# A change to a kernel

A Trainium2 kernel in raw Bass. Each change is traced through the code before it is run; then its result is given, and at the end why.

## The inputs

From the reference program:

~~~python
D_MODEL = 1024
BATCH = 1
SEQ = 512
DEPTH = 2
CHUNK = 64
Q_BLOCK = 128
MEM_LEN = 256
MLA_HEADS = 8
QK_NOPE_DIM = 64
QK_ROPE_DIM = 32
V_HEAD_DIM = 64
Q_LORA_RANK = 256
KV_LORA_RANK = 256
MLA_WIDTH = MLA_HEADS * V_HEAD_DIM
CONV_WIDTH = D_MODEL - MLA_WIDTH
CONV_TAPS = 31
IN_COLS = Q_LORA_RANK + KV_LORA_RANK + QK_ROPE_DIM + 2 * CONV_WIDTH
XA_HEADS = 4
XA_HEAD_DIM = D_MODEL // XA_HEADS
FFN_HIDDEN = ((8 * D_MODEL + 3 * 256 - 1) // (3 * 256)) * 256
ALPHA = (2.0 * DEPTH) ** 0.25
BETA = (8.0 * DEPTH) ** -0.25
ROPE_BASE = 10000.0
LN_EPS = 1e-5
RMS_EPS = 1e-6
DEPTH_2 = 1
HEAD_DIM = 64
ATTN_PAIRS = ((128, 1), (512, 4), (2048, 16))
ATTN_GROUPS = 3
ATTN_HEADS_PER_GROUP = 8
ATTN_BLOCK = 64
ROPE_THETA = 10000.0
RET_HEADS = 8
RET_QK_DIM = 64
RET_V_DIM = 128
RET_CHUNK = 128
MOE_GROUPS = 8
MOE_EXPERTS_PER_GROUP = 8
MOE_N_EXPERTS = MOE_GROUPS * MOE_EXPERTS_PER_GROUP
MOE_TOP_K = 2
MOE_HIDDEN = 512
MOE_BLOCK = 128
NORM_EPS = 1e-6
def setup_inputs(seed=0):
    out = dict(first_inputs(seed))
    for name, value in second_inputs(seed + 1).items():
        if name != "x":
            out[name + "_2"] = value
    return out
def setup_inputs(seed=0):
    import zlib
    import numpy as np
    out = dict(_drawn_inputs(seed))
    spreads = {}
    factors = {'mix_b_in': 4.368,
     'mla_q_norm': 8.0,
     'mla_kv_norm': 8.0,
     'conv_dw_b': 3.391,
     'conv_norm_g': 4.239,
     'conv_norm_b': 5.552,
     'norm_mix_w_2': 2.918,
     'b_branch_gate_2': 8.0,
     'ret_gn_w_2': 5.31,
     'norm_moe_w_2': 2.952,
     'moe_b_group_2': 6.906,
     'moe_b_expert_2': 7.187,
     'norm_final_w_2': 2.786}
    for name, (base, spread) in spreads.items():
        noise = np.random.default_rng([zlib.crc32(name.encode()), seed]).standard_normal(out[name].shape)
        drawn = base * np.exp(spread * noise) if base else spread * noise
        out[name] = jnp.asarray(drawn.astype(out[name].dtype))
    for name, factor in factors.items():
        out[name] = (out[name] * factor).astype(out[name].dtype)
    return out
~~~

## The kernel

This version passes the check below. Parts that the changes do not touch are left out, as marked.

~~~python
from contextlib import ExitStack, nullcontext
import numpy as np
import concourse.bass as bass
from concourse import mybir
F32 = mybir.dt.float32
F32R = mybir.dt.float32r
I32 = mybir.dt.int32
BF16 = mybir.dt.bfloat16
F16 = mybir.dt.float16
ALU = mybir.AluOpType
ACT = mybir.ActivationFunctionType
AX = mybir.AxisListType
P = 128
S = 512
NT = S // P
D = 1024
KD = D // P
DEPTH = 2
BANK = 512
MEM = 256
MT = MEM // P
HEADS, NOPE, ROPE, VDIM = 8, 64, 32, 64
# ... lines 23 to 26 left out
TAPS = 31
PAD = TAPS - 1
XH = 4
XHD = D // XH
# ... lines 31 to 36 left out
AH, AHD, NG = 8, 64, 3
DIL = 4
WINDOWS = ((128, 1), (512, 4), (2048, 16))
RH, RQK, RV = 8, 64, 128
GROUPS, PER_GROUP = 8, 8
EXPERTS = GROUPS * PER_GROUP
EH = 512
CAP = 64
# ... lines 45 to 49 left out
FAR = 1024.0
VCOLS = NG * P
PC_LAYER = 1 + 2 * CT + 4 + CT * TAPS + 3 * CT
PC_KR, PC_UA, PC_UG, PC_QN, PC_W = 0, 1, 1 + CT, 1 + 2 * CT, 5 + 2 * CT
# ... lines 54 to 65 left out
    def then_inc(self, semaphore, by):
        return self
class Lane:
# ... lines 69 to 73 left out
    def wait_ge(self, semaphore, value):
        if value and self.seen.get(semaphore, 0) < value:
            self.seen[semaphore] = value
            if self.engine is not None:
                self.engine.wait_ge(self.net.handles[semaphore], value)
    def tick(self, *mark):
        semaphore = f"{self.stage}_{self.name}_done"
        self.count += 1
        self.latest = (semaphore, self.count)
        self.net.note(mark, self.latest)
        return self.net.handles.get(semaphore), 1
    def lands(self, semaphore, *mark):
        self.net.landed[semaphore] = self.net.landed.get(semaphore, 0) + 16
        self.net.note(mark, (semaphore, self.net.landed[semaphore]))
        return self.net.handles.get(semaphore), 16
# ... lines 89 to 92 left out
    def matmul(self, *a, **k):
        return self.engine.matmul(*a, **k) if self.engine is not None else Nothing()
    def transpose(self, *a, **k):
        return self.engine.transpose(*a, **k) if self.engine is not None else Nothing()
    def activation(self, *a, **k):
        return self.engine.activation(*a, **k) if self.engine is not None else Nothing()
# ... lines 99 to 102 left out
    def tensor_tensor(self, *a, **k):
        return self.engine.tensor_tensor(*a, **k) if self.engine is not None else Nothing()
    def scalar_tensor_tensor(self, *a, **k):
        return self.engine.scalar_tensor_tensor(*a, **k) if self.engine is not None else Nothing()
    def tensor_tensor_reduce(self, *a, **k):
        return self.engine.tensor_tensor_reduce(*a, **k) if self.engine is not None else Nothing()
    def tensor_tensor_scan(self, *a, **k):
        return self.engine.tensor_tensor_scan(*a, **k) if self.engine is not None else Nothing()
# ... lines 111 to 120 left out
    def dma_start(self, *a, **k):
        return self.engine.dma_start(*a, **k) if self.engine is not None else Nothing()
# ... lines 123 to 128 left out
class Banks:
    def __init__(self, net):
        self.net, self.free = net, [(n, None) for n in range(8)]
    def take(self, e, *product):
        n, mark = self.free.pop(0)
# ... lines 134 to 139 left out
class Net:
# ... lines 141 to 153 left out
    def at(self, *mark):
        return self.marks.get(mark, (None, 0)) if self.counting else self.marks[mark]
    def bank(self, *product):
        return self.psum[self.bank_of[product]] if product in self.bank_of or not self.counting else self.psum[0]
    def semaphores(self):
        for stage in STAGES:
            for lane in LANES:
                if any(v[0] == f"{stage}_{lane}_done" for v in self.marks.values()):
                    self.semaphore(f"{stage}_{lane}_done")
        for name in self.landed:
            self.semaphore(name)
    def semaphore(self, name):
# ... lines 166 to 169 left out
        at = (self.nc.sbuf_base + 31) // 32 * 32
# ... lines 171 to 174 left out
    def rounded(self, x):
        return bass.AP(self.twins[x.tensor.name], x.offset, x.ap)
    def carve_from(self, offset):
        self.taken = offset
    def carve(self, name, *free, parts=P, dt=F32, twin=False):
        n = int(np.prod(free))
        words = -(-(n if dt in (F32, I32) else (n + 1) // 2) // 8) * 8
        at = self.work_at + 4 * self.taken
        self.taken += words
        assert self.taken <= WORK, self.taken / 256
        t = self.nc.alloc_sbuf_tensor_at(name, [parts, n], dt, offset=at)
        if twin:
            self.twins[t.name] = self.nc.alloc_sbuf_tensor_at(f"{name}_rounded", [parts, n], F32R, offset=at)
        v = t[:, :]
        if len(free) == 2:
            v = v.rearrange("p (a b) -> p a b", a=free[0])
        if len(free) == 3:
            v = v.rearrange("p (a b c) -> p a b c", a=free[0], b=free[1])
        if len(free) == 4:
            v = v.rearrange("p (a b c d) -> p a b c d", a=free[0], b=free[1], c=free[2])
        return v
    def memory(self):
# ... lines 197 to 218 left out
        self.xT = self.sb_twin("xT", [P, KD, S])
# ... lines 220 to 223 left out
        carve, carve_from = self.carve, self.carve_from
# ... lines 225 to 300 left out
        self.ks = [carve(f"ks{j}", NG, S) for j in range(2)]
# ... lines 302 to 343 left out
        self.mT = carve("mT", KD, S, twin=True)
        carve_from(merge_tail)
        self.mT_low = carve("mT_low", KD, S, twin=True)
        self.merge_gates = [carve(f"merge_gates{j}", S) for j in range(4)]
        assert self.taken <= XT_LOW_AT
        W = GROUPS + EXPERTS
        carve_from(ret_at)
        self.hn_low, self.hn_high = carve("hn_low", NT, D, twin=True), carve("hn_high", NT, D, twin=True)
# ... lines 352 to 358 stand in the diff
        self.down8, self.iota64 = carve("down8", 8), carve("iota64", EXPERTS)
        self.logits = carve("logits", NT, W)
# ... lines 361 to 364 left out
        self.extra, self.ends = (carve(n, EXPERTS) for n in ("extra", "ends"))
        self.first_local = carve("first_local", NT, 2)
# ... lines 367 to 373 left out
        self.chosen = [carve(f"chosen{j}", NT, 2, CAP, twin=True) for j in range(2)]
# ... lines 375 to 382 left out
        self.rank, self.wide = (carve(n, NT, EXPERTS) for n in ("rank", "wide"))
# ... lines 384 to 390 stand in the diff
        self.xeT = [carve(f"xeT{j}", KD, 2, CAP) for j in range(2)]
# ... lines 392 to 451 left out
        for half in range(2):
# ... lines 453 to 455 left out
        for half in range(2):
# ... lines 457 to 463 left out
        for half in range(2):
# ... lines 465 to 497 left out
    def load_piece(self, e, n):
        name, slot, marks = self.slots[n]
        w = self.plan[n][1]
        for mark in marks:
            e.wait_ge(*self.at(*mark))
        if n == self.up_pieces[EXPERTS - 1]["moe_w3_2"][0]:
            rows = KD // 2
# ... lines 505 to 509 left out
    def load_first_reused(self, e, n):
        halves = []
        for piece in (n, n + 1):
            name, _, marks = self.slots[piece]
            to, w, rows = self.expert_piece(piece), self.plan[piece][1], self.piece_rows(piece) // 2
            halves.append((piece, f"piece_{name}_landed", marks, to, w, rows))
        e.wait_ge(*self.at("half_used", 0))
        for piece, landed, _, to, w, rows in halves:
            e.dma_start(to[:, 0:rows, :], w[:, 0:rows, :]).then_inc(*e.lands(landed, "half_landed", piece))
        for piece, landed, marks, to, w, rows in halves:
# ... lines 520 to 523 left out
        before = -1 if n == self.early else self.split_rank[n] - 3
# ... lines 525 to 566 left out
    def product(self, e, out, lhs, rhs, kt, first=True, last=True):
        for k in range(kt):
# ... lines 569 to 574 left out
            for n, (x, y) in enumerate(terms):
                ins = e.matmul(out, x, y, start=(first and k == 0 and n == 0),
                               stop=(last and k == kt - 1 and n == len(terms) - 1))
        return ins
    def transposes(self, e, bank, blocks, width=P, lo=0):
        for j, block in enumerate(blocks):
            ins = e.transpose(bank[:, j * width:(j + 1) * width], block, self.ident[lo:lo + width, lo:lo + width])
# ... lines 582 to 585 left out
        at = slice(half * S // 2, (half + 1) * S // 2)
        return lambda k: (self.xT[:, k, at], self.xT_low[:, k, at])
    def two_by_halves_pe(self, e, n, banks, key, marks):
        for half in range(2):
            for c in range(2):
# ... lines 591 to 594 left out
                ins = self.product(e, banks[c][:, half * S // 2:(half + 1) * S // 2], self.piece_cols(n, c * P, P),
# ... lines 596 to 607 left out
    def open_transposes(self, e, bank, blocks):
        for j, block in enumerate(blocks):
            ins = e.matmul(bank[:, j * P:(j + 1) * P], block, self.ident[:, :], is_transpose=True, start=(j == 0),
# ... lines 611 to 620 left out
    def rows_to_T_act(self, e, key, i, dst, parts=(0, 4)):
        for b in parts:
            src = self.bank(key, i, b)[:, :].rearrange("p (j c) -> p j c", j=4)
            e.wait_ge(*self.at(key, "turned", i, b))
            self.high_of(e, dst[:, b:b + 4, i * P:(i + 1) * P], src).then_inc(*e.tick(key, "high", i, b))
    def rows_to_T_dve(self, e, key, i, dst, low, parts=(0, 4)):
        for b in parts:
            src = self.bank(key, i, b)[:, :].rearrange("p (j c) -> p j c", j=4)
# ... lines 629 to 666 left out
    def out_tile_pe(self, e, key, kt, lhs, lhs_ready, half, k0, n, i):
        rows = self.piece_rows(n)
        last = k0 + rows == kt
        bank = self.psum[self.bank_of[key, half, i]] if k0 else self.banks.take(e, key, half, i)
# ... lines 671 to 673 left out
        self.product(e, bank[:, :], lambda k: lhs(k0 + k, i), self.piece_cols(n, 0, BANK), rows,
                     first=(k0 == 0), last=last).then_inc(*e.tick(key, "sum", half, i, k0))
# ... lines 676 to 680 left out
        for half in range(2):
# ... lines 682 to 711 left out
    def project_out_dve(self, e, key, label, kt, scale, normed, x_from, after=None, begun=0, late=0):
        pieces = 2 * len(range(0, kt, SLOT // BANK))
        first = max(pieces // 2, 3 if normed else 0)
# ... lines 715 to 757 left out
        for name, dst, src in (("pos", self.pos_i, a["positions"][0].partition_broadcast(P)),
                               ("freq", self.freq, a["c_freq"]), ("cols", self.cols[:, :], a["cols"]),
                               ("swap_q", self.swap_q[:, :], a["c_swap_q"]), ("mask_q", self.mask_q, a["c_mask_q"])):
# ... lines 761 to 849 left out
        bank = self.banks.take(e, "q_turn", layer, g)
# ... lines 851 to 857 left out
        bank = self.banks.take(e, "q_swap", layer, g)
# ... lines 859 to 863 left out
        bank = self.banks.take(e, "q", layer, h // 2)
# ... lines 865 to 868 left out
        bank = self.banks.take(e, "k", layer, h // 2)
# ... lines 870 to 885 left out
        rows = slice(h % 2 * NOPE, (h % 2 + 1) * NOPE)
# ... lines 887 to 898 left out
        rows = slice(h % 4 * ROPE, (h % 4 + 1) * ROPE)
# ... lines 900 to 915 left out
        l, banks, at = layer, self.banks, self.at
# ... lines 917 to 961 left out
        bank = banks.take(e, "kr_swap", l)
# ... lines 963 to 1035 left out
        bank = self.banks.take(e, "zT", layer, i)
# ... lines 1037 to 1098 left out
        l, at = layer, self.at
# ... lines 1100 to 1188 left out
        l, at = layer, self.at
# ... lines 1190 to 1276 left out
        bank = self.bank("zT", layer, i)
# ... lines 1278 to 1317 left out
        l, banks, at = layer, self.banks, self.at
# ... lines 1319 to 1397 left out
        l, at, a = layer, self.at, self.a
# ... lines 1399 to 1442 left out
        l, at = layer, self.at
# ... lines 1444 to 1535 left out
        for half in range(2):
# ... lines 1537 to 1590 left out
        l, at, a = layer, self.at, self.a
# ... lines 1592 to 1625 left out
        l, at = layer, self.at
# ... lines 1627 to 1669 left out
        for mark in ready:
# ... lines 1671 to 1695 left out
        bank = self.bank("a_qk", pair, n)
# ... lines 1697 to 1713 left out
        half, part, label = n // 4, n % 2, "retention gate"
# ... lines 1715 to 1748 left out
        bank, x = self.banks.take(e, "a_v", pair, n), self.x_tile(n)
# ... lines 1750 to 1762 left out
        half, label = n // 4, "retention gate"
# ... lines 1764 to 1864 left out
        bank = self.banks.take(e, "apT", n, 2)
# ... lines 1866 to 1870 left out
        bank = self.banks.take(e, "ay", pair) if r == 0 else self.bank("ay", pair)
# ... lines 1872 to 1887 left out
        a, at = self.a, self.at
# ... lines 1889 to 1918 left out
        at = 4 * ((2 * n + hh) % 4)
# ... lines 1920 to 1979 left out
        for half in range(2):
# ... lines 1981 to 1996 left out
        bank = self.banks.take(e, "rs", h, j)
# ... lines 1998 to 2005 left out
        banks, at = self.banks, self.at
# ... lines 2007 to 2036 left out
        bank = self.banks.take(e, label, c4)
# ... lines 2038 to 2048 left out
        for name, dst, src in (("ahead", self.ahead, a["c_ahead"]), ("behind", self.behind, a["c_behind"]),
                               ("cos", self.cos_r, a["c_cos_a"]),
                               ("sin", self.sin_r, a["c_sin_a"]),
                               ("decays", self.root[:, 0:2, :], a["decays"].partition_broadcast(P))):
            e.dma_start(dst, src).then_inc(*e.lands("side_loads", "r_tables", name))
        self.load_norm(e, "ret_norm", a["ret_gn_w_2"][0], None, "ffn1b", "normed", NT - 1)
    def retention_act(self, e):
        e.begin("retention")
        at = self.at
# ... lines 2058 to 2074 left out
        for half in range(2):
# ... lines 2076 to 2084 left out
        for half in range(2):
# ... lines 2086 to 2094 left out
        for h in range(RH):
# ... lines 2096 to 2098 left out
            for i in range(NT):
                dst = self.head_rows(i, h)
# ... lines 2101 to 2141 left out
        at = (NT - 1 - j) * P
# ... lines 2143 to 2148 left out
    def retention_dve(self, e):
        e.begin("retention")
        at = self.at
# ... lines 2152 to 2191 left out
        for half in range(2):
            rows = self.y_ret[half]
# ... lines 2194 to 2205 left out
        for h in range(RH):
# ... lines 2207 to 2224 left out
            for i in range(NT):
                dst = self.head_rows(i, h)
# ... lines 2227 to 2232 left out
    def retention_pool(self, e):
        e.begin("retention")
        e.dma_start(self.slot_table.rearrange("(b c) o -> b (c o)", c=CAP),
                    self.a["c_no_row"].rearrange("(b c) o -> b (c o)", c=CAP)).then_inc(*e.lands("no_rows", "no_rows"))
# ... lines 2237 to 2252 left out
    def merge_pe(self, e):
        e.begin("merge")
        banks, at = self.banks, self.at
        y_of = {"attention": (lambda k: (self.y_attT[:, k, :], self.y_attT_low[k]), NT, [("ay_split", pair) for pair in range(4)]),
                "retention": (lambda k: (self.y_retT[:, k, :], self.y_retT_low[:, k, :]), KD, self.x_marks("y_retT"))}
        for c0, branch in self.merge_groups():
# ... lines 2259 to 2271 left out
            for c in (c0, c0 + 1):
                bank = banks.take(e, "m_branch", branch, c)
                e.wait_ge(*self.piece_ready(n))
                for mark in ready:
                    e.wait_ge(*at(*mark))
# ... lines 2277 to 2290 left out
        at = self.at
# ... lines 2292 to 2315 left out
        at = self.at
# ... lines 2317 to 2340 left out
                self.hn_split_dve(e, 0)
        self.project_out_dve(e, "merge_out", "mixer out", KD, 1.0, False, lambda i: ("ffn1b", "normed", i), normed)
# ... lines 2343 to 2373 stand in the diff
            ins = e.transpose(bank[:, 0:P], self.ident[:, :], self.ident[:, :])
        ins.then_inc(*e.tick("pe", key))
        self.banks.give((key,), "pe", key)
# ... lines 2377 to 2383 stand in the diff
    def rows_to_T_pe_f32(self, e, i):
        for b in (0, 4):
            bank = self.banks.take(e, "hnT", i, b)
            e.wait_ge(*self.at("moe_norm", "rms", i))
            self.transposes(e, bank, [self.hn_low[:, i, (b + j) * P:(b + j + 1) * P] for j in range(4)]).then_inc(
                *e.tick("pe", "hnT", i, b))
            self.banks.give(("hnT", i, b), "hnT", i, b)
    def router_act(self, e):
        e.begin("router")
        a, at = self.a, self.at
        e.wait_ge(*at("m_sum", KD - 1))
        for name, dst, src in (("tri", self.tri, a["c_tri"]),
                               ("w", self.router_w, a["router_w"].rearrange("(p t) n -> p t n", p=P)),
                               ("b", self.router_b, a["router_b"].partition_broadcast(P)),
# ... lines 2398 to 2406 stand in the diff
        self.hn_turned_act(e, NT - 1)
# ... lines 2408 to 2410 left out
    def hn_split_dve(self, e, i):
        e.wait_ge(*self.at("pe", "hnT", i, 4))
        e.wait_ge(*self.at("hn_high", i))
        self.low_of(e, self.hn_low[:, i, :], self.hn_low[:, i, :], self.hn_high[:, i, :]).then_inc(*e.tick("hn_split", i))
    def hn_turned_act(self, e, i):
        for b in (0, 4):
            e.wait_ge(*self.at("pe", "hnT", i, b))
            e.activation(self.xT[:, b:b + 4, i * P:(i + 1) * P],
                         self.bank("hnT", i, b)[:, :].rearrange("p (j c) -> p j c", j=4), ACT.Copy).then_inc(
                *e.tick("hnT", i, b))
    def router_pool(self, e):
# ... lines 2422 to 2424 left out
        e.memset(self.ones, 1.0).then_inc(*e.tick("ones"))
        for i in range(NT):
            self.root_pool(e, i, 1, "moe_norm", i)
    def first_best(self, e, out, scores, best):
# ... lines 2429 to 2433 left out
        e.tensor_tensor(self.t8, scores, best.unsqueeze(2).broadcast_to([P, NT, 8]), ALU.is_equal).then_inc(*e.tick())
# ... lines 2435 to 2439 left out
        e.tensor_tensor(out, down, top.unsqueeze(2).broadcast_to([P, NT, 8]), ALU.is_equal).then_inc(*e.tick())
    def row(self, x, n):
        return x.unsqueeze(1).broadcast_to([P, NT, n])
    def router_dve(self, e):
        e.begin("router")
        at = self.at
        W = GROUPS + EXPERTS
        logits, oh_g, ohs, wide = self.logits, self.oh_g, self.ohs, self.wide
        gmax, m1, m2 = self.v4[0], self.v4[3], self.v4[4]
        e.wait_ge(*at("router_tables", "iota"))
        e.tensor_copy(self.spread_room(self.slot_order), self.spread(self.iota64)).then_inc(*e.tick())
        e.wait_ge(*e.own())
        e.tensor_scalar(self.from_far, self.slot_order, -1.0, FAR, ALU.mult, ALU.add).then_inc(*e.tick())
        for i in range(1, NT):
            self.hn_split_dve(e, i)
        e.wait_ge(*at("pe", "router"))
        e.tensor_tensor(logits, self.bank("router")[:, 0:NT * W].rearrange("p (i w) -> p i w", i=NT),
                        self.row(self.router_b, W), ALU.add).then_inc(*e.tick("logits"))
        self.first_best(e, oh_g, logits[:, :, 0:GROUPS], gmax)
        e.wait_ge(*e.own())
        e.tensor_tensor(wide.rearrange("p i (e g) -> p i e g", e=PER_GROUP),
                        logits[:, :, GROUPS:].rearrange("p i (g e) -> p i e g", g=GROUPS),
                        oh_g.unsqueeze(2).broadcast_to([P, NT, PER_GROUP, GROUPS]), ALU.mult).then_inc(*e.tick())
# ... lines 2463 to 2469 left out
        self.first_best(e, ohs[1], s8, m2)
# ... lines 2471 to 2486 stand in the diff
        return slots.rearrange("p (a d b) -> p d b a", a=4, d=2)
    def spread_room(self, columns):
        return columns.rearrange("p (d b a) -> p d b a", d=2, b=8)
    def ranked_dve(self, e):
        rank, gmax, m1, m2, d_ = self.rank, self.v4[0], self.v4[3], self.v4[4], self.v4[5]
        e.tensor_tensor(self.g8, self.logits[:, :, 0:GROUPS], gmax.unsqueeze(2).broadcast_to([P, NT, 8]),
                        ALU.subtract).then_inc(*e.tick("g8"))
        e.tensor_tensor(d_, m2, m1, ALU.subtract).then_inc(*e.tick("apart"))
        e.tensor_copy(rank.rearrange("p i e -> p (i e)"), self.bank("rank")[:, 0:NT * EXPERTS]).then_inc(
            *e.tick("rank_copied"))
    def counts_dve(self, e):
        at = self.at
        ends, extra = self.ends, self.extra
        count = self.bank("count")[:, 0:EXPERTS]
        e.wait_ge(*at("pe", "count"))
        e.tensor_scalar(extra, count, float(CAP), None, ALU.is_gt).then_inc(*e.tick())
        for m in range(2, S // CAP):
            e.wait_ge(*e.own())
# ... lines 2505 to 2512 stand in the diff
        e.tensor_tensor(self.e15, ends.unsqueeze(1).broadcast_to([P, MORE, EXPERTS]),
                        self.iota64[:, 0:MORE].unsqueeze(2).broadcast_to([P, MORE, EXPERTS]), ALU.is_le).then_inc(*e.tick())
        e.wait_ge(*e.own())
        e.tensor_reduce(self.more_f[:, 0:MORE], self.e15, AX.X, ALU.add).then_inc(*e.tick())
        e.wait_ge(*e.own())
        e.tensor_scalar(self.more_f[:, 0:MORE], self.more_f[:, 0:MORE], float(EXPERTS - 1), None, ALU.min).then_inc(*e.tick())
        e.wait_ge(*e.own())
        e.tensor_copy(self.more_f[:, MORE:MORE + 1], ends[:, EXPERTS - 1:EXPERTS]).then_inc(*e.tick())
        e.wait_ge(*e.own())
        e.tensor_copy(self.more_i, self.more_f).then_inc(*e.tick("more"))
    def gates_dve(self, e):
        at = self.at
# ... lines 2525 to 2542 left out
    def picks_dve(self, e, n):
        pick = self.picks[n]
        e.wait_ge(*e.own())
        e.tensor_tensor(pick.rearrange("p i (g e) -> p i g e", g=GROUPS),
                        self.oh_g.unsqueeze(3).broadcast_to([P, NT, GROUPS, PER_GROUP]),
                        self.ohs[n].unsqueeze(2).broadcast_to([P, NT, GROUPS, PER_GROUP]), ALU.mult).then_inc(*e.tick())
        self.picked_dve(e, self.v4[7 + 2 * n], n, self.rank)
        self.picked_dve(e, self.v4[8 + 2 * n], n, self.row(self.iota64, EXPERTS))
    def slots_dve(self, e, n):
        rk, ex, bg, fl = self.v4[7 + 2 * n], self.v4[8 + 2 * n], self.v4[11], self.v4[12]
        self.picked_dve(e, bg, n, self.row(self.begins, EXPERTS))
        e.wait_ge(*e.own())
        e.tensor_scalar(fl, rk, float(CAP), None, ALU.is_ge).then_inc(*e.tick())
        e.wait_ge(*e.own())
        e.scalar_tensor_tensor(out=bg, in0=bg, scalar=float(EXPERTS - 1), in1=ex, op0=ALU.add,
                               op1=ALU.subtract).then_inc(*e.tick())
        e.wait_ge(*e.own())
        e.tensor_tensor(bg, bg, fl, ALU.mult).then_inc(*e.tick())
        e.wait_ge(*e.own())
        e.tensor_tensor(bg, bg, ex, ALU.add).then_inc(*e.tick())
        e.wait_ge(*e.own())
        e.scalar_tensor_tensor(out=self.slot_f[n], in0=bg, scalar=float(CAP), in1=rk, op0=ALU.mult,
# ... lines 2565 to 2578 stand in the diff
                                   start=(i == 0 and part == 0), stop=(i == NT - 1 and part == 1))
            ins.then_inc(*e.tick("pe", "rows", q, half))
            self.banks.give(("rows", q, half), "rows", q, half)
    def rows_T_pe(self, e, q):
        for half in range(2):
            bank = self.banks.take(e, "xeT", q, half)
            e.wait_ge(*self.at("rows", q, half))
            self.transposes(e, bank, [self.rows[:, half * BANK + j * P:half * BANK + (j + 1) * P] for j in range(4)]
                            ).then_inc(*e.tick("pe", "xeT", q, half))
            self.banks.give(("xeT", q, half), "xeT", q, half)
    def hidden_pe(self, e, n, wg, wu):
        self.banks.take(e, "hidden", n)
        for half in range(2):
# ... lines 2592 to 2597 left out
    def hidden_sum_pe(self, e, n, wg, wu, ks):
        bank, x = self.bank("hidden", n), self.xeT[n // 2 % 2]
        for k in ks:
            for part, w in ((0, wg), (1, wu)):
                ins = e.matmul(bank[part * CAP:(part + 1) * CAP, :], x[:, k, n % 2, :], w(k),
                               start=(k == 0), stop=(k == KD - 1))
        if ks[-1] < KD - 1:
            return ins.then_inc(*e.tick())
        ins.then_inc(*e.tick("pe", "hidden", n))
        self.banks.give(("hidden", n), "hidden", n)
    def hidden_T_pe(self, e, n):
        bank = self.banks.take(e, "ehidT", n)
        e.wait_ge(*self.at("hidden", n))
        self.transposes(e, bank, [self.hids[n % 2][:, j * P:(j + 1) * P] for j in range(EH // P)], CAP, CAP).then_inc(
            *e.tick("pe", "ehidT", n))
        self.banks.give(("ehidT", n), "ehidT", n)
    def out_pe(self, e, n, wd):
        bank, hT = self.banks.take(e, "out", n), self.ehidT[n % 2]
        e.wait_ge(*self.at("ehidT", n))
        for k in range(EH // P):
            for half in range(2):
                ins = e.matmul(bank[half * CAP:(half + 1) * CAP, :], hT[:, k, :],
                               wd[:, k, half * BANK:(half + 1) * BANK], start=(k == 0), stop=(k == EH // P - 1))
        ins.then_inc(*e.tick("pe", "out", n))
# ... lines 2622 to 2624 left out
    def upper(self, pieces):
        views = [self.expert_piece(p) for p in pieces]
        rows = KD // len(views)
        return lambda k: views[k // rows][:, k % rows, :]
    def experts_pe(self, e):
# ... lines 2630 to 2633 left out
        p01, p2h0, h12, memory = self.pair_slots
# ... lines 2635 to 2640 left out
        self.add_slot("12", h12, high[1], high[2])
        self.add_slot("xT", self.xT[:, :, :].rearrange("p k s -> p (k s)"), ("pe", "router"))
# ... lines 2643 to 2667 stand in the diff
        self.upper_pe(e, last - 1)
        self.last_upper_pe(e, last)
        self.lower_pe(e, last - 1)
        self.hidden_T_pe(e, last)
        self.lower_pe(e, last)
# ... lines 2673 to 2676 left out
        for half in range(2):
# ... lines 2678 to 2686 left out
    def slot_index_pe(self, e):
        bank = self.banks.take(e, "slot_index")
        e.wait_ge(*self.at("slot_rows"))
        e.transpose(bank[:, 0:BLOCKS], self.slot_rows.rearrange("b h c -> b (h c)"), self.ident[0:BLOCKS, 0:BLOCKS]).then_inc(
            *e.tick("pe", "slot_index"))
        self.banks.give(("slot_index",), "slot_index")
    def upper_pe(self, e, ex):
        gate, up = self.up_pieces[ex]["moe_w1_2"], self.up_pieces[ex]["moe_w3_2"]
        for piece in gate + up:
            e.wait_ge(*self.at("landed", piece))
        self.hidden_pe(e, ex, self.upper(gate), self.upper(up))
        for piece in gate + up:
            self.release(e, piece)
    def lower_pe(self, e, ex):
        d = self.down_pieces[ex]
# ... lines 2702 to 2709 stand in the diff
    def silu_act(self, e, n):
        e.wait_ge(*self.at("pe", "hidden", n))
        if n >= 2:
            e.wait_ge(*self.at("hidden", n - 2))
        e.activation(self.silus[n % 2], self.bank("hidden", n)[0:CAP, :], ACT.Silu).then_inc(*e.tick("e_silu", n))
    def hidden_T_act(self, e, n):
        e.wait_ge(*self.at("pe", "ehidT", n))
        e.activation(self.ehidT[n % 2].rearrange("p a b -> p (a b)"), self.bank("ehidT", n)[:, 0:4 * CAP],
                     ACT.Copy).then_inc(*e.tick("ehidT", n))
    def out_act(self, e, n):
        e.wait_ge(*self.at("pe", "out", n))
        if n >= OUTS:
            e.wait_ge(*self.at("stored", n - OUTS))
        else:
            e.wait_ge(*self.at("slots", 1))
        e.activation(self.outs[n % OUTS], self.bank("out", n)[:, :], ACT.Copy).then_inc(*e.tick("out", n))
    def out_pool(self, e, n, semaphore):
# ... lines 2727 to 2729 left out
        e.indirect_dma_start(out=self.y_rows[:, :], in_=self.outs[n % OUTS], in_offset=None,
                             out_offset=bass.IndirectOffsetOnAxis(ap=self.slot_index[:, n:n + 1], axis=0),
                             bounds_check=2 * 2 * S - 1, oob_is_err=False).then_inc(
            *e.lands(f"{semaphore}{n % OUTS}", "stored", n))
    def experts_pool(self, e):
        e.begin("experts")
        e.wait_ge(*self.at("no_rows"))
        e.wait_ge(*self.at("router_tables", "iota"))
# ... lines 2738 to 2744 left out
        for at in range(2 * NT):
# ... lines 2746 to 2755 left out
        e.activation(self.v4[5], self.v4[5], ACT.Exp).then_inc(*e.tick("apart_exp"))
    def experts_act(self, e):
# ... lines 2758 to 2776 stand in the diff
        self.silu_act(e, last - 1)
        self.hidden_T_act(e, last - 1)
        self.silu_act(e, last)
        self.hidden_T_act(e, last)
        self.out_act(e, last - 1)
        self.out_act(e, last)
    def rows_T_dve(self, e, q):
        for half in range(2):
            e.wait_ge(*self.at("pe", "xeT", q, half))
            e.tensor_copy(self.xeT[q % 2][:, 4 * half:4 * half + 4, :, :].rearrange("p a b c -> p (a b c)"),
                          self.bank("xeT", q, half)[:, :]).then_inc(*e.tick("xeT", q, half))
    def hidden_dve(self, e, n):
        e.wait_ge(*self.at("e_silu", n))
        if n >= 2:
            e.wait_ge(*self.at("pe", "ehidT", n - 2))
        out = self.hids[n % 2].rearrange("p (t a) -> p t a", t=EH // P)
        silu, up = (v.rearrange("p (a t) -> p t a", t=EH // P)
                    for v in (self.silus[n % 2], self.bank("hidden", n)[CAP:2 * CAP, :]))
        e.tensor_tensor(out, silu, up, ALU.mult).then_inc(
            *e.tick("hidden", n))
    def slot_index_dve(self, e):
        e.wait_ge(*self.at("slot_table"))
        for half in range(2):
            e.tensor_scalar(self.spread_room(self.slot_rows[:, half, :]), self.spread(self.slots_in), float(half), None,
                            ALU.add).then_inc(*(e.tick("slot_rows") if half else e.tick()))
        e.wait_ge(*self.at("pe", "slot_index"))
# ... lines 2803 to 2831 stand in the diff
        for j in range(MORE):
            n = EXPERTS + j
            if j % 2 == 0:
                self.gather_pe(e, n // 2)
                self.rows_T_pe(e, n // 2)
# ... lines 2837 to 2849 left out
    def more_dve(self, e):
        e.begin("more")
        for j in range(MORE):
            n = EXPERTS + j
            if j % 2 == 0:
                self.more_chosen_dve(e, n)
                self.rows_T_dve(e, n // 2)
            self.hidden_dve(e, n)
    def chosen_dve(self, e, q, local):
        for i in range(NT):
# ... lines 2860 to 2866 stand in the diff
        for n in (first, first + 1):
            base = float(n * CAP)
            for i in range(NT):
                ch, tmp = self.chosen[q % 2][:, i, n - first, :], self.e15[:, i, 0:CAP]
                e.wait_ge(*e.own())
                e.tensor_scalar(self.rounded(ch), self.slot_order, base, self.slot_f[0][:, i:i + 1], ALU.add,
                                ALU.is_equal).then_inc(*e.tick())
                e.wait_ge(*e.own())
# ... lines 2875 to 2881 stand in the diff
            self.out_pool(e, EXPERTS + j, "more_sent")
    def more_sp(self, e):
        for j in range(MORE):
            for n, (view, name) in enumerate(zip(self.more_views, ("moe_w1_2", "moe_w3_2", "moe_w2_2"))):
# ... lines 2886 to 2892 left out
                src = w[bass.ds(ex, 1), :, :].rearrange("o (p t) n -> p (o t) n", p=P)
                e.dma_start(view, src).then_inc(
# ... lines 2895 to 2897 left out
        before, latest = dict(e.seen), e.latest
# ... lines 2899 to 2906 left out
    def combine_act(self, e):
        e.begin("combine")
        e.wait_ge(*self.at("pe", "rows", EXPERTS // 2 - 1, 1))
# ... lines 2910 to 3047 left out
        for lo, half in blocks:
# ... lines 3049 to 3135 left out
~~~

## The check

Each version is built for the chip and then run in the instruction-level simulator with its race detector on. The run must end, and the outputs must be finite and agree with the reference within bounds. A version can fail by a data race, a semaphore race, a deadlock, NaN or inf, wrong values, a read of memory that it has not written, or a refusal by the build. The simulator fills memory that was never written with NaN and refuses most reads of bytes that still belong to an earlier tile. The race detector takes semaphore waits and drains, with what follows from them, as order. Queue order serves between TensorE's matmuls and transposes, except in the row-tile case below; on another engine it does not order a compute instruction's write after an earlier compute instruction's read, whatever the distance. It also counts as data races, when nothing orders them, two engines on one PSUM bank and 32-partition quadrant, reads included; two matmuls from different row tiles of one tiling mode into one bank and quadrant; and two Pool instructions in which different Q7 cores both read or both write the same 16 partitions, the cores being counted from each operand's start partition. A wait on an engine's compute instruction covers its earlier compute instructions. Most reads of SBUF or PSUM bytes last written under another tensor's name are refused, padding included.

## Change 1, to the kernel above

~~~diff
--- before.py
+++ after.py
@@ -352,7 +352,7 @@
         rows_at = self.taken
         assert rows_at == merge_tail
         carve_from(merge_tail + KD * S)
-        self.tri, self.ones = carve("tri", P), carve("ones", P)
+        self.tri, self.ones = (carve(n, P, twin=True) for n in ("tri", "ones"))
         router_at = self.taken
         self.router_w = carve("router_w", KD, W)
         self.router_b = carve("router_b", W)
@@ -384,7 +384,7 @@
         carve_from(0)
         self.outs = [carve(f"outs{j}", BANK) for j in range(OUTS - 1)]
         self.ehidT = [carve(f"ehidT{j}", EH // P, CAP) for j in range(2)]
-        self.both, self.local = (carve(n, NT, EXPERTS) for n in ("both", "local"))
+        self.both, self.local = carve("both", NT, EXPERTS, twin=True), carve("local", NT, EXPERTS)
         assert self.taken <= SLOT
         carve_from(rows_at)
         self.rows = carve("rows", D)
@@ -2343,31 +2343,39 @@
     def router_pe(self, e):
         e.begin("router")
         banks, at = self.banks, self.at
-        W = GROUPS + EXPERTS
         bank = banks.take(e, "router")
         e.wait_ge(*at("router_tables", "iota"))
         for i in range(NT):
             if i % 2 == 0:
                 self.rows_to_T_pe_f32(e, 2 + i // 2)
-            for b in (0, 4):
-                e.wait_ge(*at("hnT", i, b))
-            for k in range(KD):
-                ins = e.matmul(bank[:, i * W:(i + 1) * W], self.xT[:, k, i * P:(i + 1) * P], self.router_w[:, k, :],
-                               start=(k == 0), stop=(k == KD - 1))
-            ins.then_inc(*(e.tick("pe", "router") if i == NT - 1 else e.tick()))
+            if i != 2:
+                self.logits_pe(e, bank, i, range(KD))
+            if i == 1:
+                self.logits_pe(e, bank, 2, range(KD // 4))
+            if i == 2:
+                self.logits_pe(e, bank, 2, range(KD // 4, KD))
         banks.give(("router",), "logits")
         self.keep_busy_pe(e, "busy_routing", 50)
         bank = banks.take(e, "rank")
         e.wait_ge(*at("both"))
-        e.wait_ge(*at("ones"))
-        both = self.both.rearrange("p i e -> p (i e)")
-        e.matmul(bank[:, 0:NT * EXPERTS], self.tri, both, start=True, stop=False).then_inc(*e.tick())
+        e.wait_ge(*at("counting_units", "tri"))
+        e.wait_ge(*at("counting_units", "ones"))
+        both, ones = self.rounded(self.both.rearrange("p i e -> p (i e)")), self.rounded(self.ones)
+        e.matmul(bank[:, 0:NT * EXPERTS], self.rounded(self.tri), both, start=True, stop=False).then_inc(*e.tick())
         for n in range(1, NT):
-            ins = e.matmul(bank[:, n * EXPERTS:NT * EXPERTS], self.ones, both[:, 0:(NT - n) * EXPERTS], start=False,
+            ins = e.matmul(bank[:, n * EXPERTS:NT * EXPERTS], ones, both[:, 0:(NT - n) * EXPERTS], start=False,
                            stop=(n == NT - 1))
         ins.then_inc(*e.tick("pe", "rank"))
         banks.give(("rank",), "rank_copied")
-        self.keep_busy_pe(e, "busy_ranked", 12)
+        self.count_pe(e)
+    def logits_pe(self, e, bank, i, ks):
+        W = GROUPS + EXPERTS
+        for b in (0, 4):
+            e.wait_ge(*self.at("hnT", i, b))
+        for k in ks:
+            ins = e.matmul(bank[:, i * W:(i + 1) * W], self.xT[:, k, i * P:(i + 1) * P], self.router_w[:, k, :],
+                           start=(k == 0), stop=(k == KD - 1))
+        ins.then_inc(*(e.tick("pe", "router") if (i, ks[-1]) == (NT - 1, KD - 1) else e.tick()))
     def keep_busy_pe(self, e, key, count):
         bank = self.banks.take(e, key)
         for _ in range(count):
@@ -2377,7 +2385,7 @@
     def count_pe(self, e):
         bank = self.banks.take(e, "count")
         for j in range(NT):
-            ins = e.matmul(bank[:, 0:EXPERTS], self.ones, self.both[:, j, :], start=(j == 0),
+            ins = e.matmul(bank[:, 0:EXPERTS], self.rounded(self.ones), self.rounded(self.both[:, j, :]), start=(j == 0),
                            stop=(j == NT - 1))
         ins.then_inc(*e.tick("pe", "count"))
         self.banks.give(("count",), "counted")
@@ -2398,9 +2406,13 @@
                                ("down", self.down8, a["c_down8"].partition_broadcast(P)),
                                ("assign", self.assign, a["c_assign"]),
                                ("iota", self.iota64, a["c_iota64"].partition_broadcast(P))):
-            e.dma_start(dst, src).then_inc(*e.lands("side_loads", "router_tables", name))
+            e.dma_start(dst, src).then_inc(*e.lands("units_load" if name == "tri" else "side_loads", "router_tables", name))
         for i in range(NT):
             self.square_act(e, i, self.hn_high[:, i, :], "moe_norm", ("merge_out", "added", 1, i))
+            if i == 0:
+                for name, units, mark in (("tri", self.tri, ("router_tables", "tri")), ("ones", self.ones, ("ones",))):
+                    e.wait_ge(*at(*mark))
+                    e.activation(self.rounded(units), units, ACT.Copy).then_inc(*e.tick("counting_units", name))
             if i:
                 self.hn_turned_act(e, i - 1)
                 self.hn_high_act(e, i - 1)
@@ -2471,16 +2483,16 @@
         e.wait_ge(*e.own())
         e.tensor_tensor(self.t8, ohs[0], ohs[1], ALU.add).then_inc(*e.tick())
         e.wait_ge(*e.own())
-        e.tensor_tensor(self.both.rearrange("p i (g e) -> p i g e", g=GROUPS),
+        e.tensor_tensor(self.rounded(self.both.rearrange("p i (g e) -> p i g e", g=GROUPS)),
                         oh_g.unsqueeze(3).broadcast_to([P, NT, GROUPS, PER_GROUP]),
                         self.t8.unsqueeze(2).broadcast_to([P, NT, GROUPS, PER_GROUP]), ALU.mult).then_inc(*e.tick("both"))
         e.wait_ge(*at("pe", "rank"))
         ranks = self.bank("rank")[:, 0:NT * EXPERTS].rearrange("p (i e) -> p i e", i=NT)
-        e.scalar_tensor_tensor(out=self.first_local, in0=self.both[:, :, 0:2], scalar=FAR, in1=ranks[:, :, 0:2],
+        e.scalar_tensor_tensor(out=self.first_local, in0=self.rounded(self.both[:, :, 0:2]).bitcast(F32), scalar=FAR, in1=ranks[:, :, 0:2],
                                op0=ALU.mult, op1=ALU.subtract).then_inc(*e.tick("first_local"))
         e.wait_ge(*e.own())
         self.chosen_dve(e, 0, self.first_local)
-        e.scalar_tensor_tensor(out=self.local.rearrange("p i e -> p (i e)"), in0=self.both.rearrange("p i e -> p (i e)"),
+        e.scalar_tensor_tensor(out=self.local.rearrange("p i e -> p (i e)"), in0=self.rounded(self.both.rearrange("p i e -> p (i e)")).bitcast(F32),
                                scalar=FAR, in1=self.bank("rank")[:, 0:NT * EXPERTS], op0=ALU.mult,
                                op1=ALU.subtract).then_inc(*e.tick("local"))
     def spread(self, slots):
@@ -2505,8 +2517,8 @@
             e.scalar_tensor_tensor(out=extra, in0=count, scalar=float(m * CAP), in1=extra, op0=ALU.is_gt,
                                    op1=ALU.add).then_inc(*(e.tick("counted") if m == S // CAP - 1 else e.tick()))
         e.wait_ge(*e.own())
-        e.wait_ge(*at("ones"))
-        e.tensor_tensor_scan(ends, self.ones[:, 0:EXPERTS], extra, 0.0, ALU.mult, ALU.add).then_inc(*e.tick())
+        e.wait_ge(*at("counting_units", "ones"))
+        e.tensor_tensor_scan(ends, self.rounded(self.ones[:, 0:EXPERTS]).bitcast(F32), extra, 0.0, ALU.mult, ALU.add).then_inc(*e.tick())
         e.wait_ge(*e.own())
         e.tensor_tensor(self.begins, ends, extra, ALU.subtract).then_inc(*e.tick())
         e.wait_ge(*e.own())
@@ -2565,14 +2577,14 @@
                                op1=ALU.add).then_inc(*e.tick())
         e.wait_ge(*e.own())
         e.tensor_copy(self.slot_i[n], self.slot_f[n]).then_inc(*e.tick("slots", n))
-    def gather_pe(self, e, q):
+    def gather_pe(self, e, q, halves=(0, 1)):
         ch = self.chosen[q % 2]
-        for half in range(2):
+        for half in halves:
             bank = self.banks.take(e, "rows", q, half)
-            e.wait_ge(*self.at("chosen", q))
             for i in range(NT):
                 e.wait_ge(*self.at("hn_split", i))
             for i in range(NT):
+                e.wait_ge(*self.at("chosen", q, i))
                 for part, hn in enumerate((self.hn_high, self.hn_low)):
                     ins = e.matmul(bank[:, :], self.rounded(ch[:, i, :, :].rearrange("p a c -> p (a c)")),
                                    self.rounded(hn[:, i, half * BANK:(half + 1) * BANK]),
@@ -2643,25 +2655,30 @@
         assert len(self.slots) == self.dense + FIRST_PIECES
         self.gather_pe(e, 0)
         self.rows_T_pe(e, 0)
-        self.count_pe(e)
         self.upper_pe(e, 0)
         self.upper_pe(e, 1)
         self.hidden_T_pe(e, 0)
+        self.gather_pe(e, 1)
         self.lower_pe(e, 0)
-        self.gather_pe(e, 1)
+        self.hidden_T_pe(e, 1)
         self.rows_T_pe(e, 1)
-        self.hidden_T_pe(e, 1)
         self.lower_pe(e, 1)
-        for n in range(3, EXPERTS - 1):
-            if n % 2 == 0:
-                self.gather_pe(e, n // 2)
+        self.upper_pe(e, 2)
+        self.gather_pe(e, 2, (0,))
+        self.hidden_T_pe(e, 2)
+        self.gather_pe(e, 2, (1,))
+        self.lower_pe(e, 2)
+        self.slot_index_pe(e)
+        self.upper_pe(e, 3)
+        self.rows_T_pe(e, 2)
+        self.hidden_T_pe(e, 3)
+        for n in range(5, EXPERTS - 1):
             self.upper_pe(e, n - 1)
             if n % 2 == 0:
                 self.rows_T_pe(e, n // 2)
-            if n == 5:
-                self.slot_index_pe(e)
-            if n > 3:
-                self.lower_pe(e, n - 2)
+            self.lower_pe(e, n - 2)
+            if n % 2:
+                self.gather_pe(e, (n + 1) // 2)
             self.hidden_T_pe(e, n - 1)
         last = EXPERTS - 1
         self.lower_pe(e, last - 2)
@@ -2702,8 +2719,8 @@
         e.wait_ge(*self.at("landed", d))
         self.out_pe(e, ex, self.expert_piece(d))
         self.release(e, d)
-    def rows_act(self, e, q):
-        for half in range(2):
+    def rows_act(self, e, q, halves=(0, 1)):
+        for half in halves:
             e.wait_ge(*self.at("pe", "rows", q, half))
             e.activation(self.rows[:, half * BANK:(half + 1) * BANK], self.bank("rows", q, half)[:, :],
                          ACT.Copy).then_inc(*e.tick("rows", q, half))
@@ -2758,19 +2775,25 @@
         e.begin("experts")
         self.rows_act(e, 0)
         self.silu_act(e, 0)
+        self.silu_act(e, 1)
         self.hidden_T_act(e, 0)
-        self.silu_act(e, 1)
+        self.rows_act(e, 1)
         self.out_act(e, 0)
-        self.rows_act(e, 1)
         self.hidden_T_act(e, 1)
         self.out_act(e, 1)
         self.gates_act(e)
-        for n in range(3, EXPERTS - 1):
-            if n % 2 == 0:
-                self.rows_act(e, n // 2)
+        self.silu_act(e, 2)
+        self.rows_act(e, 2, (0,))
+        self.hidden_T_act(e, 2)
+        self.rows_act(e, 2, (1,))
+        self.out_act(e, 2)
+        self.silu_act(e, 3)
+        self.hidden_T_act(e, 3)
+        for n in range(5, EXPERTS - 1):
             self.silu_act(e, n - 1)
-            if n > 3:
-                self.out_act(e, n - 2)
+            self.out_act(e, n - 2)
+            if n % 2:
+                self.rows_act(e, (n + 1) // 2)
             self.hidden_T_act(e, n - 1)
         last = EXPERTS - 1
         self.out_act(e, last - 2)
@@ -2803,29 +2826,32 @@
         e.tensor_copy(self.slot_index, self.bank("slot_index")[:, 0:BLOCKS]).then_inc(*e.tick("slot_index"))
     def experts_dve(self, e):
         e.begin("experts")
-        for n in range(EXPERTS + 1):
-            if 0 < n < EXPERTS and n % 2 == 0:
-                e.wait_ge(*self.at("local"))
-                if n >= 4:
-                    e.wait_ge(*self.at("pe", "rows", n // 2 - 2, 1))
-                self.chosen_dve(e, n // 2, self.local[:, :, n:n + 2])
-            if n == 0:
-                self.ranked_dve(e)
-                self.picks_dve(e, 0)
-                self.picks_dve(e, 1)
-            if n >= 1:
-                self.hidden_dve(e, n - 1)
-            if n < EXPERTS and n % 2 == 0:
+        self.ranked_dve(e)
+        self.picks_dve(e, 0)
+        self.rows_T_dve(e, 0)
+        self.picks_dve(e, 1)
+        self.counts_dve(e)
+        self.slots_dve(e, 0)
+        self.hidden_dve(e, 0)
+        self.slots_dve(e, 1)
+        self.later_chosen_dve(e, 1)
+        self.hidden_dve(e, 1)
+        self.rows_T_dve(e, 1)
+        for n in range(3, EXPERTS + 1):
+            if n % 2 and n + 1 < EXPERTS:
+                self.later_chosen_dve(e, (n + 1) // 2)
+            self.hidden_dve(e, n - 1)
+            if n % 2 == 0 and n < EXPERTS:
                 self.rows_T_dve(e, n // 2)
-            if n == 0:
-                self.counts_dve(e)
-                self.slots_dve(e, 0)
-            if n == 1:
-                self.slots_dve(e, 1)
-            if n == 4:
+            if n == 3:
                 self.slot_index_dve(e)
             if n == 5:
                 self.gates_dve(e)
+    def later_chosen_dve(self, e, q):
+        e.wait_ge(*self.at("local"))
+        if q >= 2:
+            e.wait_ge(*self.at("pe", "rows", q - 2, 1))
+        self.chosen_dve(e, q, self.local[:, :, 2 * q:2 * q + 2])
     def more_pe(self, e):
         e.begin("more")
         views = self.more_views
@@ -2860,7 +2886,7 @@
             e.tensor_tensor(self.rounded(self.chosen[q % 2][:, i, :, :]),
                             self.from_far.unsqueeze(1).broadcast_to([P, 2, CAP]),
                             local[:, i, :].unsqueeze(2).broadcast_to([P, 2, CAP]),
-                            ALU.is_equal).then_inc(*(e.tick("chosen", q) if i == NT - 1 else e.tick()))
+                            ALU.is_equal).then_inc(*e.tick("chosen", q, i))
     def more_chosen_dve(self, e, first):
         q = first // 2
         e.wait_ge(*self.at("pe", "rows", q - 2, 1))
@@ -2875,7 +2901,7 @@
                 e.tensor_scalar(tmp, self.slot_order, base, self.slot_f[1][:, i:i + 1], ALU.add, ALU.is_equal).then_inc(*e.tick())
                 e.wait_ge(*e.own())
                 e.tensor_tensor(self.rounded(ch), self.rounded(ch).bitcast(F32), tmp, ALU.add).then_inc(
-                    *(e.tick("chosen", q) if (n, i) == (first + 1, NT - 1) else e.tick()))
+                    *(e.tick("chosen", q, i) if n == first + 1 else e.tick()))
     def more_pool(self, e):
         e.begin("more")
         for j in range(MORE):
~~~

### Trace

**1. Inventory, in diff order.**
- `tri`, `ones` get F32R twins at the same address; so does `both`. Sizes do not change.
- `router_pe`: the logits move into `logits_pe`, and tile 2 is split into k 0..1 and k 2..7 around `rows_to_T_pe_f32(e, 3)`. The rank product uses F32R. `busy_ranked` goes, and `count_pe` moves here from `experts_pe`.
- `router_act`: the tri load lands on a new semaphore `units_load`, and two ACT copies tick `("counting_units", ...)`.
- `router_dve`, `counts_dve`: `both` and `ones` are written or read under their rounded names.
- `gather_pe`, `rows_act` take `halves`; `chosen` is marked per tile `i`.
- `experts_pe`, `experts_act`, `experts_dve` are reordered; `more_chosen_dve` ticks per tile.

**2. Names and first writes of the twins.** Who writes `tri_rounded`? The DMA writes `tri`. ACT waits `("router_tables", "tri")`, reads `tri` and writes `self.rounded(units)`. `ones` is the same, after the Pool memset's `tick("ones")`. PE waits both `counting_units` marks before the rank product. `counts_dve` scans `self.rounded(self.ones[:, 0:EXPERTS]).bitcast(F32)` after the `ones` unit, so it reads the name last written. `both` is written under `both_rounded`, all 4 × 64 columns, and the rank and count products and the `first_local` and `local` instructions read that name. The printed lines hold no plain read of `both`; left-out lines such as 2525 to 2542 cannot be checked. All values are 0, 1 or small sums, so rounding loses nothing.

**3. Operand legality.** The F32R operands are pairwise F32R, and their producers (an ACT copy, a DVE `tensor_tensor`) write F32R. The widths are 256, 192, 128 and 64 columns, all within a bank. `scalar_tensor_tensor` has one PSUM input, `ranks`; the Trainium skill's PSUM page allows at most one from VectorE. Legal.

**4. Tri semaphore.** Does a reader of tri still rely on `iota` alone? The only printed reader besides ACT is the rank product, which waits `counting_units`. `units_load` receives one DMA of 16, so no other increment can meet its wait.

**5. ACT waiting on Pool at i == 0.** Can Pool need ACT's later work first? The memset stands before the `root_pool` loop. Lines 2422 to 2424 are left out, so its own waits are unseen. On the printed order the chain is memset, ACT copy, later squares, with no back edge.

**6. Split logits.** i=0: transposes of tile 2, then logits 0. i=1: logits 1, then logits 2 with ks 0..1, `start` at k=0. i=2: transposes of tile 3 into other banks, then k 2..7 with no start. i=3: logits 3. Does a start clear an open group? By the PSUM page a start clears the written bits of the whole bank on the 32-partition quadrants the matmul writes, here all four. Logits 2 starts after 1 is complete, and logits 3 after k=7 of tile 2. Nothing else writes this bank between. The `("pe", "router")` tick fires at (3, 7).
PE now waits `hnT 2` before transposing tile 3. ACT makes `hnT 2` after square 3, which waits `added`, not a tile 3 transpose. No cycle.

**7. PSUM banks.** Number the takes from rank, rotating over eight: 0 rank, 1 count, 2-3 rows0, 4-5 xeT0, 6 hidden0, 7 hidden1, 8 ehidT0 (needs `rank_copied`), 9 rows1.0 (`counted`), 10 rows1.1 (rows 0.0), 11 out0, 12 ehidT1, 13-14 xeT1 (xeT 0.1, hidden 0), 15 out1 (hidden 1), 16 hidden2 (ehidT0), 17 rows2.0, 18 ehidT2, 19 rows2.1 (out0), 20 out2, 21 slot_index (xeT 1.0), 22 hidden3, 23-24 xeT2 (out1, hidden2), 25 ehidT3.
Each mark comes from an ACT or DVE instruction that precedes the dependent one. `counted` precedes `hidden_dve(0)`, so take 9 is not blocked. From n=5 there are five takes per trip; n=9 takes hidden8 (rows4.0), out7, rows5 (ehidT6, hidden7), ehidT8 (xeT4.0), all earlier work.

**8. Opening order across three engines.** PE: gather 0, rows_T 0, up 0, up 1, hT 0, gather 1, low 0, hT 1, rows_T 1, low 1. ACT: rows 0, silu 0, silu 1, hT 0, rows 1, out 0, hT 1, out 1. DVE: rows_T 0, counts, slots 0, hidden 0, slots 1, chosen 1, hidden 1, rows_T 1. Is `rows_act(1)` ahead of something PE needs before gather 1? PE's hT 0 needs only DVE hidden 0. `out_act(0)` waits `slots 1`, which precedes chosen 1. It runs through.
Next, PE: up 2, gather 2.0, hT 2, gather 2.1, low 2, slot index, up 3. ACT: silu 2, rows 2.0, hT 2, rows 2.1, out 2, silu 3. DVE: chosen 2, hidden 2, slot index, hidden 3, rows_T 2. `slot_index_dve` waits for PE after low 2, and low 2 needs only ehidT 2, so there is no cycle. `slot_table` comes from left-out lines.

**9. Steady state and the end.** n=5: PE up 4, low 3, gather 3, hT 4; ACT silu 4, out 3, rows 3, hT 4; DVE chosen 3, hidden 4. n=6: PE up 5, rows_T 3, low 4, hT 5. n=61: gather 31, DVE q=31. n=62: rows_T 31, low 60; the printed tail then does low 61. On DVE n=63 makes no chosen 32 because of `n + 1 < EXPERTS`, and n=64 runs hidden 63. No expert is skipped.

**10. Buffer reuse.**
- `rows` is rewritten by `rows_act(q)` after `("pe", "rows", q, half)`, which follows rows_T q-1 on PE.
- `xeT[q % 2]` is written after `("pe", "xeT", q, half)`. rows_T 3 follows up 5, so up 2 and up 3 have ended.
- `ehidT[n % 2]`: hT 2 follows low 0, hT 3 follows low 1, hT 4 follows low 3.
- `silus[0]` waits `hidden 0`, and `hids` waits `("pe", "ehidT", n - 2)`.
- `chosen` waits `("pe", "rows", q - 2, 1)`.

**11. Per-tile chosen marks.** gather waits `("chosen", q, i)` before tile i's products. In `more_chosen_dve` the tick at `first + 1` follows the write for `first`, and a wait covers earlier instructions. A left-out use of the old mark `("chosen", q)` would fail a lookup; none is printed.

**12. Weight pieces.** Low 2 now precedes up 3. Would the load of down 2 wait for up 3's release? The slot list is left out, as are the table's waits. With pieces of 4096 words and several slots, down 2 would reuse a much earlier piece. This stays a residual risk, not a finding.

**13. DVE neighbours.** `picks_dve(1)` now follows `rows_T_dve(0)` and opens with `e.wait_ge(*e.own())`. `counts_dve` then writes `extra`, which the printed parts of `picks_dve` do not name.

**14. Weighing.** No printed line yields a fault. The riskiest new access is the F32R read of `ones` and `tri`, closed by the two `counting_units` waits. What remains lies in unseen waits: piece slots, the slot table and the Pool memset. The forecast is a pass.

Verdict before the run: it passes the check (chance of passing: 82 in 100).

### Result

The version passed the check. It also gave the right result on a Trainium2 chip.

## Why change 1 passed

A near version read memory that it had not written, or went out of bounds:

~~~text
RuntimeError: Attempt to read data for sbuf tensor both_258 (id: 235) accessed memory that's potentially conflicting with
  - both_rounded_259 (line 187, 
~~~

From that version to this one:

~~~diff
--- before.py
+++ after.py
@@ -2489,9 +2489,9 @@
         e.wait_ge(*at("pe", "rank"))
         ranks = self.bank("rank")[:, 0:NT * EXPERTS].rearrange("p (i e) -> p i e", i=NT)
-        e.scalar_tensor_tensor(out=self.first_local, in0=self.both[:, :, 0:2], scalar=FAR, in1=ranks[:, :, 0:2],
+        e.scalar_tensor_tensor(out=self.first_local, in0=self.rounded(self.both[:, :, 0:2]).bitcast(F32), scalar=FAR, in1=ranks[:, :, 0:2],
                                op0=ALU.mult, op1=ALU.subtract).then_inc(*e.tick("first_local"))
         e.wait_ge(*e.own())
         self.chosen_dve(e, 0, self.first_local)
-        e.scalar_tensor_tensor(out=self.local.rearrange("p i e -> p (i e)"), in0=self.both.rearrange("p i e -> p (i e)"),
+        e.scalar_tensor_tensor(out=self.local.rearrange("p i e -> p (i e)"), in0=self.rounded(self.both.rearrange("p i e -> p (i e)")).bitcast(F32),
                                scalar=FAR, in1=self.bank("rank")[:, 0:NT * EXPERTS], op0=ALU.mult,
                                op1=ALU.subtract).then_inc(*e.tick("local"))
@@ -2519,5 +2519,5 @@
         e.wait_ge(*e.own())
         e.wait_ge(*at("counting_units", "ones"))
-        e.tensor_tensor_scan(ends, self.ones[:, 0:EXPERTS], extra, 0.0, ALU.mult, ALU.add).then_inc(*e.tick())
+        e.tensor_tensor_scan(ends, self.rounded(self.ones[:, 0:EXPERTS]).bitcast(F32), extra, 0.0, ALU.mult, ALU.add).then_inc(*e.tick())
         e.wait_ge(*e.own())
         e.tensor_tensor(self.begins, ends, extra, ALU.subtract).then_inc(*e.tick())
~~~

The place where it could most easily have broken is the second name on one address. After the change `both` is written only as `self.rounded(self.both.rearrange("p i (g e) -> p i g e", g=GROUPS))`, and `ones`, first set by `e.memset(self.ones, 1.0)`, is written again by the ACT copy into `self.rounded(units)`. The check states the rule: most reads of bytes last written under another tensor's name are refused.

Three VectorE reads keep to it: `first_local` and `local` read `self.rounded(...both...).bitcast(F32)`, and the scan reads `self.rounded(self.ones[:, 0:EXPERTS]).bitcast(F32)`. The matmuls read the rounded names too.

The near version read `self.both[:, :, 0:2]` plainly for `first_local`, the whole of `both` for `local`, and plain `self.ones` in the scan. Its message names `both_258` against `both_rounded_259`. The first such read in program order is likely the `first_local` one; the message does not name the instruction. The plain read of `ones` breaks the same rule, but no run shows it being refused.

The order of the copies is kept by PE's waits on `("counting_units", "tri")` and `("counting_units", "ones")`, and by the scan's wait on the latter. `ones` is set to 1.0, and `both` is made from the picks in `oh_g` and `ohs`, so 0, 1 or 2 at most; the rounded form should lose nothing there. `tri` is loaded from `c_tri`, whose values are not printed.

The trace in hindsight. Step 2 decided it: it matched each printed read of `both` and `ones` with the name last written, which is what the near version's refusal turns on.

Two steps say more than the printed lines hold. Step 12's "With pieces of 4096 words" fits the down piece, which `out_pe` reads as 4 rows of 1024 columns, but the size of the other pieces and the number of slots are not printed. Step 8's "low 2 needs only ehidT 2" is too narrow: `lower_pe` also waits `("landed", d)`, the load that step 12 takes up.

Steps 5, 8 and 12 left Pool's lines before the memset, `slot_table` and the piece slots to left-out code. Step 2 could not see the remaining reads of `both`, and step 11 the remaining uses of the old `chosen` mark. The pass settles these for the simulator, and the chip run gave the right result.

To carry over. When a buffer's writer moves to an aliased name of another dtype, follow every remaining reader, on engines other than the one that wanted the new dtype too, and check that it reads the name last written.
